# A change to a kernel

A Trainium2 kernel in raw Bass. Each change is traced through the code before it is run; then its result is given, and at the end why.

## The inputs

From the reference program:

~~~python
D_MODEL = 1024
BATCH = 1
SEQ = 256
DEPTH = 1
N_META = 16
GDN_HEADS = 8
GDN_DK = 128
GDN_DV = 128
CONV_WIDTH = 4
CHUNK = 64
ATT_HEADS = 8
ATT_KV_HEADS = 2
ATT_HD = 128
ATT_GROUP = ATT_HEADS // ATT_KV_HEADS
IDX_HEADS = 8
IDX_HD = 64
TOPK_MAX = 256
Q_BLOCK = 128
ROPE_THETA = 10000.0
D_FF = 4 * D_MODEL
EPS = 1e-6
GDN_QK_W = GDN_HEADS * GDN_DK
GDN_V_W = GDN_HEADS * GDN_DV
ATT_Q_W = ATT_HEADS * ATT_HD
ATT_KV_W = ATT_KV_HEADS * ATT_HD
SPLITS = (GDN_QK_W, GDN_QK_W, GDN_V_W, GDN_V_W, GDN_HEADS, GDN_HEADS,
          ATT_Q_W, ATT_KV_W, ATT_KV_W, IDX_HEADS * IDX_HD, IDX_HD, IDX_HEADS,
          D_MODEL, D_MODEL)
N_IN = sum(SPLITS)
DEPTH_2 = 2
N_A_LAYERS = DEPTH_2 // 2
N_B_LAYERS = DEPTH_2 - N_A_LAYERS
RET_HEADS = 4
RET_QK_DIM = D_MODEL // RET_HEADS
RET_V_DIM = 2 * RET_QK_DIM
RET_CHUNK = 128
DIFF_HEAD_DIM = 64
DIFF_HEADS = D_MODEL // (2 * DIFF_HEAD_DIM)
D_FF_2 = ((8 * D_MODEL // 3 + 127) // 128) * 128
CONV_WIDTH_2 = 3
ROPE_BASE = 10000.0
def setup_inputs(seed=0):
    out = dict(first_inputs(seed))
    for name, value in second_inputs(seed + 1).items():
        if name != "x":
            out[name + "_2"] = value
    return out
def setup_inputs(seed=0):
    import zlib
    import numpy as np
    out = dict(_drawn_inputs(seed))
    spreads = {}
    factors = {'post_mlp_norm': 2.693,
     'a_norm_post_2': 4.49,
     'kv_norm_2': 5.011,
     'b_norm_pre_2': 7.735,
     'b_norm_post_2': 63.671,
     'b_subln_2': 58.531,
     'ffn_norm_pre_2': 2.99,
     'ffn_norm_post_2': 4.402,
     'ffn_conv_b_2': 3.004}
    for name, (base, spread) in spreads.items():
        noise = np.random.default_rng([zlib.crc32(name.encode()), seed]).standard_normal(out[name].shape)
        drawn = base * np.exp(spread * noise) if base else spread * noise
        out[name] = __import__('jax').numpy.asarray(drawn.astype(out[name].dtype))
    for name, factor in factors.items():
        out[name] = (out[name] * factor).astype(out[name].dtype)
    return out
~~~

## The kernel

This version passes the check below. Parts that the changes do not touch are left out, as marked.

~~~python
import math
from contextlib import ExitStack
import numpy as np
import concourse.bass as bass
from concourse import mybir
F32 = mybir.dt.float32
F32R = mybir.dt.float32r
ALU = mybir.AluOpType
ACT = mybir.ActivationFunctionType
AX = mybir.AxisListType
P = 128
D = 1024
KT = D // P
NCOL = 256
META = 16
SEQ = 256
T1 = META + SEQ
H1 = 8
# ... lines 19 to 24 left out
FT2 = FF2 // P
LAMBDA_INIT = 0.8 - 0.6 * math.exp(-0.3)
BIG = 1e30
# ... lines 28 to 34 stand in the diff
for _name, _count in STREAM:
    FIRST[_name] = _at
    _at += _count
# ... lines 38 to 52 left out
CCOL = {}
_at = 0
for _name, _count in CONST1:
    CCOL[_name] = _at
# ... lines 57 to 60 left out
    CCOL[_name] = _at
# ... lines 62 to 66 left out
RETENTION = [("gate", 0), ("hi", 0), ("silu", 0), ("gate", 1), ("hi", 1), ("silu", 1), ("product", 0), ("readout", 0),
             ("gate", 2), ("hi", 2), ("silu", 2), ("product", 1), ("readout", 1), ("gate", 3), ("hi", 3), ("silu", 3),
             ("squares", 0), ("root", 0), ("product", 2), ("readout", 2), ("gate", 4), ("hi", 4), ("finish", 0),
             ("squares", 1), ("root", 1), ("product", 3), ("readout", 3), ("high", 0), ("gate", 5), ("hi", 5),
             ("low", 0), ("finish", 1), ("squares", 2), ("silu", 4), ("silu", 5), ("high", 1), ("gate", 6), ("hi", 6),
# ... lines 72 to 77 stand in the diff
        self.eng, self.sem, self.n = eng, sem, 0
    def link(self, ins):
        ins.then_inc(self.sem, 1)
        self.n = self.n + 1
        self.eng.wait_ge(self.sem, self.n)
def slots(eng, name, step, body=4, chain=None, links=0, lead=0):
    first, count = FIRST[name], dict(STREAM)[name]
# ... lines 85 to 88 left out
        before = chain.n if chain else 0
# ... lines 90 to 98 left out
def program(nc, stream, params, const1, const2, x_in, x_tok, gains, y_out):
    ctx = ExitStack()
    with ctx:
# ... lines 102 to 104 left out
        def at(name, off, shape, dt=F32):
            return nc.alloc_sbuf_tensor_at(name, shape, dt, offset=base + off)
# ... lines 107 to 118 left out
        eps = nxt("eps", [P, 2])
# ... lines 120 to 127 left out
        lamt = nxt("lamt", [P, 8])
# ... lines 129 to 134 left out
        rstd = nxt("rstd", [P, T1])
# ... lines 136 to 140 left out
        rhead = rstd[0:16]
        PC = -(-cursor[0] // 64) * 64
        c1 = at("c1", PC, [P, NC1])
# ... lines 144 to 147 left out
        B = HB + 8704
# ... lines 149 to 172 left out
        hf = at("hf", B + 96768, [P, 4, 2, SEQ])
# ... lines 174 to 206 left out
        rq = at("rq", B + 17408, [P, 8, SEQ])
        rk = at("rk", B + 25600, [P, 8, SEQ])
        rv = at("rv", B + 33792, [P, 2, 2048])
        rg = at("rg", B + 50176, [P, 16, SEQ])
        rp = at("rp", B + 66560, [P, 4, 384])
        ro = at("ro", B + 72704, [P, 16, SEQ])
# ... lines 213 to 225 left out
        x2hi = at("x2hi", B + 17408, [P, 8, SEQ], F32R)
        x2lo = at("x2lo", B + 25600, [P, 8, SEQ], F32R)
        dk = at("dk", B + 33792, [P, 8, SEQ])
        dq = at("dq", B + 41984, [P, 8, SEQ])
        dv = at("dv", B + 50176, [P, 2, 1024])
        lm2 = at("lm2", B + 58368, [P, 16, SEQ])
        am = at("am", B + 74752, [P, 8, SEQ])
        aT = at("aT", B + 84992, [P, 2, 2, P])
        lm2s = (at("lm2a", B + 100864, [P, 16, P]), lm2)
        ams = (at("ama", B + 109056, [P, 8, P]), am)
# ... lines 236 to 244 stand in the diff
        def sem(name):
            return ctx.enter_context(nc.semaphore(name))
        w_loaded = [sem(f"w_loaded{r}") for r in range(RAW_N)]
        hi_ready = sem("hi_ready")
        lo_ready = sem("lo_ready")
        slot_done = sem("slot_done")
        pair_free = [sem(f"pair_free{n}") for n in range(2)]
# ... lines 252 to 265 left out
        def S(name):
            if name not in named:
                named[name] = sem(name)
            return named[name]
        filled = [0] * 4
        USE = {}
        def use(bank, *names):
            for name in names:
                filled[bank] += 1
                USE[name] = (bank, filled[bank], 0)
# ... lines 276 to 284 left out
        def fill(name, it=0):
            bank, n, per = USE[name]
            if n > 1 or per:
                nc.tensor.wait_ge(aux_free[bank], n - 1 + it * per)
            return AUX[bank]
        def is_full(ins, name):
            ins.then_inc(aux_full[USE[name][0]], 1)
        def full(eng, name, it=0):
            bank, n, per = USE[name]
            eng.wait_ge(aux_full[bank], n + it * per)
            return AUX[bank]
        def is_free(ins, name):
            ins.then_inc(aux_free[USE[name][0]], 1)
        def pcol(name, n=0, count=1):
            return par[:, PCOL[name] + n:PCOL[name] + n + count]
        def pdyn(name, n, count=1):
# ... lines 301 to 305 left out
        ident = cst("ident")
# ... lines 307 to 327 left out
        for hh in range(16):
# ... lines 329 to 382 left out
        for hh in range(4):
            use(hh, f"rs{hh}")
        for hh in range(5):
# ... lines 386 to 390 left out
        use_turn("ffn0")
        use_turn("diff")
        for n in range(4):
# ... lines 394 to 407 stand in the diff
                return
            nc.scalar.wait_ge(w_loaded[s0 % 4], 16 * (s0 // 4 + 1) + 16 * it)
            if s0 >= RAW_N:
                nc.scalar.wait_ge(slot_done, s0 - RAW_N + 1 + 4 * it)
            nc.scalar.copy(whi[:, s0 % 4], raw[:, s0 % 4]).then_inc(hi_ready, 1)
        def load_lo(s0, it):
            if s0 >= NSLOT:
                return
            nc.vector.wait_ge(hi_ready, s0 + 1 + 4 * it)
            nc.vector.tensor_tensor(wlo[:, s0 % 4], raw[:, s0 % 4], whi[:, s0 % 4].bitcast(F32),
                                    ALU.subtract).then_inc(lo_ready, 1)
        def slot_in(s0, it):
            nc.tensor.wait_ge(lo_ready, s0 + 1 + 4 * it)
        def pair_in(u0, it, per):
            if u0 >= 2:
                nc.tensor.wait_ge(pair_free[u0 % 2], u0 // 2 + it * per)
        def mm3(out, s0, kt, cols, hi, lo, start, stop, swap=False):
# ... lines 425 to 432 left out
        def feature_slot(s0, pair, hi, lo, ready=None, pace=2):
            T = hi.shape[-1]
            step = pace if ready else KT
            for k1 in range(0, KT, step):
                if ready:
                    nc.tensor.wait_ge(S(ready), k1 // step + 1)
                for t in range(2):
                    for kt in range(k1, k1 + step):
                        ins = mm3(PS[pair][:, t, 0:T], s0, kt, slice(t * P, t * P + P), hi[:, kt], lo[:, kt], kt == 0,
                                  kt == KT - 1)
            return ins
        def token_slot(s0, out, hi, lo, cols, m, t0):
            for kt in range(KT):
                ins = mm3(out, s0, kt, cols, hi[:, kt, t0:t0 + m], lo[:, kt, t0:t0 + m], kt == 0, kt == KT - 1,
                          swap=True)
            return ins
# ... lines 449 to 455 stand in the diff
        for name, count in STREAM:
            pair_first[name] = n
            n += count // GROUP.get(name, 1)
        def pe_layer(name, hi, lo, body=4, lead=0, ready=None, pace=2, pre=None):
            def step(s0, it, j):
                u0 = pair_first[name] + j
                slot_in(s0, it)
                pair_in(u0, it, body // 2)
                feature_slot(s0, u0 % 2, hi, lo, ready=ready if j == 0 else None, pace=pace).then_inc(slot_done, 1)
# ... lines 465 to 476 stand in the diff
                    pair_in(u, 0, 0)
                end = min(4 * g + 4, kts)
                pe.wait_ge(S(ready), count(end))
                wh, wl = quarters(whi, s), quarters(wlo, s)
                for c in range(2):
                    for kt in range(4 * g, end):
                        xh, xl = (a[:, kt, c * P:c * P + P] for a in (hi, lo))
                        for n, (a, b) in enumerate(((xh, wh), (xh, wl), (xl, wh))):
                            ins = nc.tensor.matmul(PS[u % 2][:, c], a, b[:, kt - 4 * g], start=kt == 0 and n == 0,
# ... lines 486 to 491 stand in the diff
            for c in range(2):
                for b in range(4):
                    pe.wait_ge(S("h_" + tag), 4 * c + b + 1)
                    for q in range(2):
                        kt = 2 * b + q
# ... lines 497 to 502 left out
        def pe_spread(name):
            nc.tensor.wait_ge(S("r_" + name), 1)
            b = fill("rstd_" + name)
            for c in range(2):
                ins = nc.tensor.matmul(b[:, c * P:c * P + P], rcol[:, c:c + 1].to_broadcast([P, P]), ident, start=True,
                                       stop=True)
            is_full(ins, "rstd_" + name)
# ... lines 510 to 514 left out
        def bc(a, n):
            return a.unsqueeze(1).to_broadcast([a.shape[0], n, a.shape[1]])
        def wide(a, w):
            return a.rearrange("p (n w) -> p n w", w=w)
        def after(eng, name, it=0):
            bank, n, per = USE[name]
            eng.wait_ge(aux_free[bank], n + it * per)
        def pair_done(eng, u):
            eng.wait_ge(pair_free[u % 2], u // 2 + 1)
# ... lines 524 to 564 left out
        def pool_body(pool, own):
# ... lines 566 to 594 left out
            for k in range(2):
                def tail(s0, it, j):
# ... lines 597 to 604 left out
                    nc.gpsimd.tensor_tensor(flo[:, bass.ds(j + 4 * it, 1)], fu[:, s0 % 2].unsqueeze(1),
                                            fhi[:, bass.ds(j + 4 * it, 1)].bitcast(F32), ALU.subtract).then_inc(S("f_lo"), 1)
# ... lines 607 to 609 left out
                if k == 0:
                    pool.wait_ge(S("ndlo"), 1)
                    pool_gain(pool, "do")
        def act_pre(act, own, pre):
            for b in range(4):
                k = full(act, f"turn_{pre}{b}")
                for q in range(2):
                    kt = 2 * b + q
                    ins = nc.scalar.activation(xhi[:, kt, 0:SEQ], k[:, q * SEQ:q * SEQ + SEQ], ACT.Copy,
                                               scale=pcol(PRE_GAIN[pre], kt))
# ... lines 620 to 623 left out
            nc.scalar.activation(rcol[:], s2[:], ACT.Sqrt, scale=1.0 / D, bias=eps[:, 0:1]).then_inc(S("root_" + pre), 1)
# ... lines 625 to 632 left out
        def act_high_mix(act):
            for c in range(4):
                act.wait_ge(S("xf_mix"), c + 1)
                a = slice(2 * c, 2 * c + 2)
                nc.scalar.copy(xhi[:, a], xf[:, a]).then_inc(S("xhi_mix"), 1)
        def act_layer_out(act, own, name, pre=None):
# ... lines 639 to 647 stand in the diff
                        else:
                            act.wait_ge(S("tile_" + tag), half + 1)
                        n = 2 * half + c
                        nc.scalar.activation(junk[:, c * 512:c * 512 + 512], PS[u % 2][:, c], ACT.Square, accum_out=ss[:, n:n + 1])\
                            .then_inc(S("ss_" + tag), 1)
                        if half:
                            act.wait_ge(S("ss_" + tag), n + 1)
                            nc.scalar.activation(rc[:, c:c + 1], ss[:, n:n + 1], ACT.Sqrt, scale=1.0 / D,
                                                 bias=bs[:, c:c + 1]).then_inc(S("root_" + tag), 1)
# ... lines 657 to 663 left out
        def act_body(act, own):
            act.wait_ge(set_up, 1)
            nc.scalar.activation(gtmp[:, 2, 0, 1:2], eps[:, 0:1], ACT.Sqrt)
            for c in range(4):
# ... lines 668 to 670 left out
                nc.scalar.activation(sq[:, a], h[:, a], ACT.Square).then_inc(S("sq_mix"), 1)
# ... lines 672 to 677 left out
            act.wait_ge(slot_done, 1)
            nc.scalar.copy(ik[:], PS[0][:, 0, 0:T1])
            nc.scalar.copy(smf[0:24], PS[0][0:24, 1, 0:T1]).then_inc(pair_free[0], 1)
            load_hi(3, 0)
            act.wait_ge(par_in, 16)
            def conv(s0, it, j):
# ... lines 684 to 687 left out
                for t in range(2):
                    col = (2 * j + t) * 4 + 3 + it * 32
                    ins = nc.scalar.activation(ctmp[:, u0 % 2, t], PS[u0 % 2][:, t, 0:T1], ACT.Copy,
                                               scale=pdyn("conv", col))
# ... lines 692 to 793 left out
        def pv_count(t, hh):
            return t * 6 + (hh // 4) * 3 + hh % 4 + 1
# ... lines 796 to 859 left out
        def act_head_squares(act, tag, g):
            after(act, f"o2_{g}" if tag == "ng" else f"dp1_{g}")
            src, squares, _, _ = HEADS[tag]
            a = slice(4 * g, 4 * g + 4)
            nc.scalar.activation(squares[:, a], src[:, a], ACT.Square).then_inc(S(tag + "sq"), 1)
        def head_norm_act(act, tag):
            src, _, hi, _ = HEADS[tag]
            act_head_root(act, tag + "sum", 8, SEQ, 1.0 / P)
            for n in range(4):
                after(act, f"{tag}{n}")
                a = slice(2 * n, 2 * n + 2)
                nc.scalar.copy(hi[:, a], src[:, a]).then_inc(S(tag + "hi"), 1)
        def act_second(act, own):
# ... lines 873 to 877 left out
            def values(s0, it, j):
                u0 = pair_first["rv"] + j
                act.wait_ge(slot_done, s0 + 1 + 4 * it)
                for c in range(2):
                    ins = nc.scalar.activation(rv[:, c, bass.ds(j * NCOL + 4 * NCOL * it, NCOL)],
                                               PS[u0 % 2][:, c, 0:NCOL], ACT.Copy, scale=rcol[:, c:c + 1])
                ins.then_inc(pair_free[u0 % 2], 1)
                load_hi(s0 + 3, it)
# ... lines 886 to 888 left out
            def silu(j):
                pair_done(act, pair_first["rg"] + j)
                g = rg[:, 2 * j:2 * j + 2]
                nc.scalar.activation(g, g, ACT.Silu).then_inc(S("rg"), 1)
# ... lines 893 to 906 left out
            def high(hh):
                a = slice(4 * hh, 4 * hh + 4)
                act.wait_ge(S("ro_done"), hh + 1)
                nc.scalar.copy(rhi[:, a], ro[:, a]).then_inc(S("rhi"), 1)
            todo = {"hi": slot_hi, "silu": silu, "readout": readout, "root": root, "high": high}
            for name, n in RETENTION:
                if name in todo:
# ... lines 914 to 932 stand in the diff
                    act.wait_ge(S("rmax2"), 2 * n + t + 1)
                    for q in range(4 * n, 4 * n + 4):
# ... lines 935 to 973 stand in the diff
            def high(q, row, n0, it):
                act.wait_ge(S("f_prod"), n0 + 1 + 4 * it)
                nc.scalar.copy(fhi[:, row], fu[:, q].unsqueeze(1)).then_inc(S("f_hi"), 1)
            def conv(s0, it, j):
# ... lines 978 to 982 left out
                act.wait_ge(pair_free[u0 % 2], u0 // 2 + 1 + 2 * it)
                if n0 >= 2:
                    act.wait_ge(S("f_prod"), n0 - 1 + 4 * it)
                for t in range(2):
                    ins = nc.scalar.activation(ft[:, p, t], fy[:, p, t], ACT.Identity,
                                               scale=pdyn(f"f_conv{k}", (t * FT2 + j) * 3 + 2 + 12 * it),
                                               bias=pdyn(f"f_bias{k}", t * FT2 + j + 4 * it))
# ... lines 990 to 999 left out
        def dve_mix(dve, own):
            for n in range(2):
                dve.wait_ge(S("sq_mix"), 2 * n + 2)
                a, b = slice(4 * n, 4 * n + 2), slice(4 * n + 2, 4 * n + 4)
                nc.vector.tensor_tensor(sq[:, a], sq[:, a], sq[:, b], ALU.add).then_inc(S("sum_mix"), 1)
# ... lines 1005 to 1020 left out
                    scaled(c + 1)
                low(c)
# ... lines 1023 to 1031 stand in the diff
                        dve.wait_ge(S("ht_in"), 16)
                    for c in range(2):
                        dve.wait_ge(S("ss_" + tag), 2 * half + c + 1)
                        ins = nc.vector.tensor_tensor(yt[:, c, a], PS[u % 2][:, c], gp[:, a], ALU.mult)
                        if c:
                            ins.then_inc(pair_free[u % 2], 1)
# ... lines 1038 to 1040 left out
                        if half:
                            dve.wait_ge(S("root_" + tag), c + 1)
                            own.link(nc.vector.reciprocal(rc[:, c:c + 1], rc[:, c:c + 1]))
                            for b in range(4):
                                f = slice(256 * b, 256 * b + 256)
                                nc.vector.scalar_tensor_tensor(ht[:, c, f], yt[:, c, f], rc[:, c:c + 1], ht[:, c, f],
                                                               ALU.mult, ALU.add).then_inc(S("h_" + tag), 1)
# ... lines 1048 to 1051 left out
            for b in range(4):
                dve.wait_ge(S("xhi_" + pre), b + 1)
                k = AUX[USE[f"turn_{pre}{b}"][0]]
                for q in range(2):
                    kt = 2 * b + q
# ... lines 1057 to 1061 left out
            nc.vector.reciprocal(rcol[:], rcol[:]).then_inc(S("r_" + pre), 1)
            if pre != "diff":
                dve.wait_ge(S("xlo_" + pre), KT)
# ... lines 1065 to 1375 left out
        def dve_second(dve, own):
# ... lines 1377 to 1398 left out
            def gate(j):
                s, u = FIRST["rg"] + j, pair_first["rg"] + j
                dve.wait_ge(slot_done, s + 1)
                nc.vector.tensor_tensor(rg[:, 2 * j:2 * j + 2], PS[u % 2][:, :, 0:SEQ], bc(rstd[:, 0:SEQ], 2),
                                        ALU.mult).then_inc(pair_free[u % 2], 1)
                if j < 3:
                    load_lo(s + 3, 0)
            def finish(hh):
# ... lines 1407 to 1410 left out
                dve.wait_ge(S("rg"), 2 * hh + 2)
                nc.vector.tensor_tensor(ro[:, a], ro[:, a], rg[:, a], ALU.mult).then_inc(S("ro_done"), 1)
# ... lines 1413 to 1419 left out
                if name in todo:
                    todo[name](n)
# ... lines 1422 to 1450 stand in the diff
                    for c in range(2):
                        name = f"ds{t}_{n}_{c}"
                        b = full(dve, name)
                        is_free(nc.vector.scalar_tensor_tensor(lm2s[t][:, 4 * n + c:4 * n + c + 3:2, 0:W],
                                                               wide(b[:], SEQ)[:, :, 0:W], 64 ** -0.5, bc(past, 2),
                                                               ALU.mult, ALU.add), name)
                    for c in range(2):
# ... lines 1458 to 1468 stand in the diff
                                                     lamt[:, 4:5], None, ALU.mult))
                    for hh in (2 * n, 2 * n + 1):
                        ins = nc.vector.tensor_scalar(lm2s[t][:, 2 * hh + 1, 0:W], lm2s[t][:, 2 * hh + 1, 0:W],
                                                      dinv2[:, t, hh:hh + 1], None, ALU.mult)
                    own.link(ins)
                    for hh in (2 * n, 2 * n + 1):
# ... lines 1475 to 1484 stand in the diff
                p = s0 % 2
                dve.wait_ge(slot_done, s0 + 1 + 4 * it)
                nc.vector.tensor_tensor(fy[:, p], PS[u0 % 2][:, :, 0:SEQ], bc(rstd[:, 0:SEQ], 2), ALU.mult)\
                    .then_inc(pair_free[u0 % 2], 1)
# ... lines 1489 to 1503 left out
        def pe_norm_mix(pe):
            b = fill("norm_mix")
            keep_warm("small", 10)
            for kt in (0, 1, 4, 5):
                if kt % 4 == 0:
                    pe.wait_ge(S("sum_mix"), kt // 4 + 1)
# ... lines 1510 to 1808 left out
        def pe_head_sums(pe, name, parts, T, heads):
            b = fill(name)
            n = 0
            for src, sem_name, count in parts:
                for hh in range(8):
                    if count:
                        pe.wait_ge(S(sem_name), count)
# ... lines 1816 to 1822 left out
        def pe_head_norm(pe, tag, layer):
            pe_head_sums(pe, tag + "sum", ((HEADS[tag][1], tag + "sq", None),), SEQ, 8)
            keep_warm(layer, 8)
            pe.wait_ge(S(tag + "r"), 1)
            for n in range(4):
                b = fill(f"{tag}{n}")
                for q in range(2):
                    ins = nc.tensor.matmul(b[:, q * SEQ:(q + 1) * SEQ],
                                           ident[0:8, 2 * n + q:2 * n + q + 1].to_broadcast([8, P]), rhead[0:8, 0:SEQ],
                                           start=True, stop=True)
                is_full(ins, f"{tag}{n}")
            keep_warm(layer, 6)
        def pe_token_slot(name, s0, it, j, hi, lo):
            u0 = pair_first[name] + j
            slot_in(s0, it)
            pair_in(u0, it, 2)
            for c in range(2):
                ins = token_slot(s0, PS[u0 % 2][:, c, 0:NCOL], hi, lo, slice(0, NCOL), P, c * P)
            ins.then_inc(slot_done, 1)
        def pe_tokens(pe, name, hi, lo):
            slots(pe, name, lambda s0, it, j: pe_token_slot(name, s0, it, j, hi, lo))
        def pe_second(pe):
            x_hi, x_lo = xhi[:, :, 0:SEQ], xlo[:, :, 0:SEQ]
            pe_layer("rq", x_hi, x_lo, ready="xlo_ret", pace=1, pre="ret")
# ... lines 1847 to 1859 left out
            def gate(j):
# ... lines 1861 to 1863 left out
                feature_slot(s, u % 2, x_hi, x_lo).then_inc(slot_done, 1)
            def product(hh):
                after(pe, f"rs{hh}")
                for e in range(2):
                    b = fill(f"ro{hh}_{e}")
                    for q in range(2):
                        a = slice((4 * hh + 2 * e + q) * P, (4 * hh + 2 * e + q + 1) * P)
                        lo = slice(q * SEQ, q * SEQ + P)
                        up = slice(q * SEQ + P, (q + 1) * SEQ)
# ... lines 1873 to 1885 left out
                if name in todo:
                    todo[name](n)
            pe_post_layer(pe, "ro", rhi, rlo, "rlo", 16, lambda end: end // 4)
# ... lines 1889 to 1900 stand in the diff
                        b = fill(f"ds{t}_{n}_{c}")
                        r = slice(64 * c, 64 * c + 64)
                        for q in range(2):
# ... lines 1904 to 1919 stand in the diff
                        for c in range(1 + t):
                            ins = nc.tensor.matmul(b[:, (g % 4) * P:(g % 4) * P + P], dv[:, c, g * P:g * P + P],
                                                   aT[:, g % 2, c], start=c == 0, stop=c == t)
                        if g % 4 == 3:
# ... lines 1924 to 1931 stand in the diff
            pe_layer(f"fu{k}", xhi[:, :, 0:SEQ], xlo[:, :, 0:SEQ], lead=2, ready=f"xlo_ffn{k}", pace=1, pre=f"ffn{k}")
            pe_post_layer(pe, f"fd{k}", fhi, flo, "f_lo", FT2, lambda end: FT2 * k + end)
# ... lines 1934 to 1952 left out
def slots_of(w):
    k, n = w.shape
    if k % D:
        w = np.concatenate([w, np.zeros((-k % D, n), w.dtype)])
        k = w.shape[0]
    return w.reshape(k // D, KT, P, n // NCOL, NCOL).transpose(3, 0, 2, 1, 4).reshape(-1, P, KT, NCOL)
# ... lines 1959 to 1964 stand in the diff
def constants():
    f = np.float32
    i = np.arange(P)
    same16 = (i[:, None] // 16) == (i[None, :] // 16)
    up = i[:, None] <= i[None, :]
    c = {"ident": np.eye(P), "window": np.tile(np.arange(32) == 15, (P, 1)), "upper": up, "upper16": up & same16, "ones16": same16,
         "spread": (i[:, None] == i[None, :] % 16), "head": i[:, None] // 16 == np.arange(8)[None, :]}
# ... lines 1972 to 1978 left out
    for tag, dim in (("a", 128), ("i", 64)):
# ... lines 1980 to 1983 left out
        for m in range(P):
            lo = m % dim < dim // 2
# ... lines 1986 to 1997 left out
    return (np.concatenate([np.asarray(c[n], f) for n, _ in CONST1], 1),
            np.concatenate([np.asarray(c[n], f) for n, _ in CONST2], 1))
def laid_out(v):
    w = v["w_in"][0]
    at = np.cumsum([0, 1024, 1024, 1024, 1024, 8, 8, 1024, 256, 256, 512, 64, 8, 1024, 1024])
# ... lines 2003 to 2005 left out
    kv = v["w_kv_2"]
    parts = {"small": small, "qkv": w[:, 0:3072], "iq": iq, "av": av, "ak": ak, "aq": aq, "z": gz, "ga": gate_a,
# ... lines 2008 to 2020 stand in the diff
        assert s.shape[0] == count, (name, s.shape, count)
        made.append(s)
    cols = {"pre_mix": tiles_of(v["pre_mix_norm"][0]),
# ... lines 2024 to 2026 left out
            "kv": tiles_of(v["kv_norm_2"]), "b_pre": tiles_of(v["b_norm_pre_2"][0]),
            "subln": tiles_of(v["b_subln_2"][0]),
            "alog": np.tile(v["a_log"][0][None], (P, 1)), "dtb": np.tile(v["dt_bias"][0][None], (P, 1)),
            "lam": np.tile(v["b_lambda_2"][0].reshape(1, 256), (P, 1))}
# ... lines 2031 to 2034 left out
    c1, c2 = constants()
# ... lines 2036 to 2038 left out
    return {"gains": np.tile(np.stack(post)[:, None], (1, P, 1)),
# ... lines 2040 to 2053 left out
~~~

## The check

Each version is built for the chip and then run in the instruction-level simulator with its race detector on. The run must end, and the outputs must be finite and agree with the reference within bounds. A version can fail by a data race, a semaphore race, a deadlock, NaN or inf, wrong values, a read of memory that it has not written, or a refusal by the build. The simulator fills memory that was never written with NaN and refuses most reads of bytes that still belong to an earlier tile. The race detector takes semaphore waits and drains, with what follows from them, as order. Queue order serves between TensorE's matmuls and transposes, except in the row-tile case below; on another engine it does not order a compute instruction's write after an earlier compute instruction's read, whatever the distance. It also counts as data races, when nothing orders them, two engines on one PSUM bank and 32-partition quadrant, reads included; two matmuls from different row tiles of one tiling mode into one bank and quadrant; and two Pool instructions in which different Q7 cores both read or both write the same 16 partitions, the cores being counted from each operand's start partition. A wait on an engine's compute instruction covers its earlier compute instructions. Most reads of SBUF or PSUM bytes last written under another tensor's name are refused, padding included.

## Change 1, to the kernel above

~~~diff
--- before.py
+++ after.py
@@ -28,7 +28,7 @@
 TAKEN = -3e38
 STREAM = [("small", 1), ("qkv", 12), ("iq", 2), ("av", 1), ("ak", 1), ("aq", 4), ("gb", 4), ("z", 4),
           ("ga", 4), ("wbd", 4), ("wbg", 4), ("wout", 4), ("up", 16), ("down", 16), ("rq", 4), ("rk", 4),
-          ("rv", 8), ("rg", 8), ("ro", 8), ("fu0", 22), ("fd0", 12), ("dk", 4), ("dq", 4), ("dv", 4),
+          ("rv", 8), ("rg", 8), ("ro", 8), ("fu0", 22), ("fd0", 12), ("dkq", 8), ("dv", 4),
           ("do", 4), ("fu1", 22), ("fd1", 12)]
 FIRST = {}
 _at = 0
@@ -72,6 +72,8 @@
              ("low", 1), ("root", 2), ("squares", 3), ("finish", 2), ("gate", 7), ("hi", 7), ("root", 3), ("silu", 6),
              ("silu", 7), ("high", 2), ("finish", 3), ("low", 2), ("high", 3), ("low", 3)]
 GATE_SLOTS = [(name, j) for name in ("gb", "z", "ga") for j in range(4)]
+DIFF = [("dk", 0), ("dk", 1), ("dk", 2), ("dq", 0), ("dq", 1), ("dq", 2), ("dk", 3), ("dq", 3)]
+HEAD_STEPS = [(t, 2 * n + q) for n in range(4) for t in range(2) for q in range(2)]
 CHUNKS = [(META, P), (META + P, P), (0, META)]
 class Chain:
     def __init__(self, eng, sem):
@@ -236,9 +238,9 @@
         dstat = at("dstat", B + 113152, [P, 4, 2, 16])
         dmax, dsum, dinv, dinv2 = (dstat[:, n] for n in range(4))
         do = at("do", B + 17408, [P, 8, SEQ])
-        dsq = at("dsq", B + 92672, [P, 8, SEQ])
-        dhi = at("dhi", B + 76288, [P, 8, SEQ], F32R)
-        dlo = at("dlo", B + 84480, [P, 8, SEQ], F32R)
+        dsq = at("dsq", B + 25600, [P, 8, SEQ])
+        dhi = at("dhi", B + 33792, [P, 8, SEQ], F32R)
+        dlo = at("dlo", B + 41984, [P, 8, SEQ], F32R)
         HEADS = {"ng": (og, gsq, ghi, glo), "nd": (do, dsq, dhi, dlo)}
         PS = [ctx.enter_context(nc.psum_tensor(f"lin{n}", [P, 2, 512], F32)) for n in range(2)]
         AUX = [ctx.enter_context(nc.psum_tensor(f"aux{n}", [P, 512], F32)) for n in range(4)]
@@ -394,14 +396,15 @@
             for t in range(2):
                 for c in range(2):
                     use(2 * t + c, f"ds{t}_{n}_{c}")
-        for t in range(2):
-            for hh in range(H1):
+        for n in range(4):
+            for t, hh in HEAD_STEPS[4 * n:4 * n + 4]:
                 use(hh % 2, f"dt{t}_{hh}")
                 if hh % 4 == 3:
-                    use(2 + hh // 4, f"dp{t}_{hh // 4}")
-        use(0, "ndsum")
-        for n in range(4):
-            use((n + 1) % 4, f"nd{n}")
+                    use(2 + t, f"dp{t}_{hh // 4}")
+            if n % 2:
+                use(n // 2, f"ndsum{n // 2}")
+                for k in (n - 1, n):
+                    use(1 - n // 2, f"nd{k}")
         use_turn("ffn1")
         def load_hi(s0, it):
             if s0 >= NSLOT:
@@ -449,7 +452,7 @@
         POST = {"wout": "postmix", "down": "postmlp", "ro": "postret", "do": "postdiff", "fd0": "postffn0",
                 "fd1": "postffn1"}
         PRE_GAIN = {"mlp": "pre_mlp", "ret": "a_pre", "ffn0": "f_pre0", "diff": "kv", "ffn1": "f_pre1"}
-        LAYER_OF = {"mlp": "up", "ret": "rq", "ffn0": "fu0", "diff": "dk", "ffn1": "fu1"}
+        LAYER_OF = {"mlp": "up", "ret": "rq", "ffn0": "fu0", "diff": "dkq", "ffn1": "fu1"}
         GROUP = {"wout": 2, "down": 8, "ro": 4, "do": 2, "fd0": 6, "fd1": 6}
         pair_first = {}
         n = 0
@@ -465,12 +468,17 @@
                 if pre and j == 0:
                     pe_spread(pre)
             slots(nc.tensor, name, step, body, lead=lead)
+        def part_of(name, j):
+            if name == "do":
+                return j % 2, j // 2
+            return j // GROUP[name], j % GROUP[name]
         def quarters(w, s0):
             return w[:, s0 % 4].rearrange("p (k a) n -> p k (a n)", a=2)
-        def pe_post_layer(pe, name, hi, lo, ready, kts, count):
+        def pe_post_layer(pe, name, hi, lo, ready, kts, count, between=None):
             tag, group = POST[name], GROUP[name]
             for j in range(dict(STREAM)[name]):
-                s, g, half = FIRST[name] + j, j % group, j // group
+                s = FIRST[name] + j
+                half, g = part_of(name, j)
                 u = pair_first[name] + half
                 slot_in(s, 0)
                 if g == 0:
@@ -486,6 +494,8 @@
                                                    stop=kt == kts - 1 and n == 2)
                     if c == 0 and g == group - 1:
                         ins.then_inc(S("tile_" + tag), 1)
+                    if c == 0 and between:
+                        between(j)
                 ins.then_inc(slot_done, 1)
         def pe_turn(pe, tag, pre):
             banks = [fill(f"turn_{pre}{b}") for b in range(4)]
@@ -639,9 +649,10 @@
             tag, group, count = POST[name], GROUP[name], dict(STREAM)[name]
             nc.scalar.activation(gtmp[:, 2, 0, 1:2], eps[:, 0:1], ACT.Sqrt)
             for j in range(count):
-                s, half = FIRST[name] + j, j // group
+                s = FIRST[name] + j
+                half, g = part_of(name, j)
                 u = pair_first[name] + half
-                if j % group == group - 1:
+                if g == group - 1:
                     for c in range(2):
                         if c:
                             act.wait_ge(slot_done, s + 1)
@@ -914,19 +925,11 @@
                     todo[name](n)
             act_layer_out(act, own, "ro", "ffn0")
             act_ffn(act, own, 0)
-            for j in range(4):
-                s = FIRST["dk"] + j
-                if j == 2:
-                    for b in range(4):
-                        after(act, f"turn_diff{b}")
-                    for kt in range(KT):
-                        ins = nc.scalar.activation(x2hi[:, kt], hf[:, kt // 2, kt % 2], ACT.Copy, scale=pcol("b_pre", kt))
-                    ins.then_inc(S("x2hi"), 1)
-                load_hi(s + 3, 0)
-            act.wait_ge(S("lam"), 1)
-            nc.scalar.activation(lamt[:, 2:4], lamt[:, 0:2], ACT.Exp).then_inc(S("lam_exp"), 1)
-            for j in range(4):
-                load_hi(FIRST["dq"] + j + 3, 0)
+            for b in range(4):
+                after(act, f"turn_diff{b}")
+            for kt in range(KT):
+                nc.scalar.activation(x2hi[:, kt], hf[:, kt // 2, kt % 2], ACT.Copy, scale=pcol("b_pre", kt))\
+                    .then_inc(S("x2hi"), 1)
             def exponentials(n):
                 for t in range(2):
                     W = P + t * P
@@ -935,39 +938,65 @@
                         ins = nc.scalar.activation(lm2s[t][:, q, 0:W], lm2s[t][:, q, 0:W], ACT.Exp,
                                                    bias=dmax[:, t, q:q + 1], accum_out=dsum[:, t, q:q + 1])
                     ins.then_inc(S("exp2"), 1)
-            for j in range(4):
+            def values(j):
                 s, u = FIRST["dv"] + j, pair_first["dv"] + j
                 act.wait_ge(slot_done, s + 1)
                 for c in range(2):
                     ins = nc.scalar.activation(dv[:, c, j * NCOL:(j + 1) * NCOL], PS[u % 2][:, c, 0:NCOL], ACT.Copy,
                                                scale=rcol[:, c:c + 1])
                 ins.then_inc(pair_free[u % 2], 1)
-                if j < 3:
-                    load_hi(s + 3, 0)
-                if j:
-                    exponentials(j - 1)
+                load_hi(s + 3, 0)
+            def turned(n):
+                for t, hh in HEAD_STEPS[4 * n:4 * n + 4]:
+                    W = P + t * P
+                    b = full(act, f"dt{t}_{hh}")
+                    k = HEAD_STEPS.index((t, hh))
+                    if k >= 2:
+                        weighted_sum_done(act, k - 2)
+                    is_free(nc.scalar.copy(aT[:, hh % 2, 0:1 + t], wide(b[:, 0:W], P)), f"dt{t}_{hh}")
+            def heads_out(g):
+                for t in range(2):
+                    b = full(act, f"dp{t}_{g}")
+                    is_free(nc.scalar.copy(do[:, 4 * g:4 * g + 4, t * P:t * P + P], wide(b[:], P)), f"dp{t}_{g}")
+                for t in range(2):
+                    after(act, f"dp{t}_{g}")
+                a = slice(4 * g, 4 * g + 4)
+                nc.scalar.activation(dsq[:, a], do[:, a], ACT.Square).then_inc(S("ndsq"), 1)
+            def heads_root(g):
+                pair_done(act, pair_first["dkq"] + 7)
+                b = full(act, f"ndsum{g}")
+                if g:
+                    for n in (0, 1):
+                        full(act, f"nd{n}")
+                is_free(nc.scalar.activation(rhead[0:4, 0:SEQ], b[0:4, 0:SEQ], ACT.Sqrt, scale=1.0 / P,
+                                             bias=eps[0:4, 0:1]), f"ndsum{g}")
+            def heads_high(g):
+                for n in (2 * g, 2 * g + 1):
+                    after(act, f"nd{n}")
+                    a = slice(2 * n, 2 * n + 2)
+                    nc.scalar.copy(dhi[:, a], do[:, a]).then_inc(S("ndhi"), 1)
+            for j in range(8):
+                load_hi(FIRST["dkq"] + j + 3, 0)
+                if j == 1:
+                    act.wait_ge(S("lam"), 1)
+                    nc.scalar.activation(lamt[:, 2:4], lamt[:, 0:2], ACT.Exp).then_inc(S("lam_exp"), 1)
+                if j >= 5:
+                    exponentials(j - 5)
+            values(0)
             exponentials(3)
-            for t in range(2):
-                W = P + t * P
-                for hh in range(H1 + 1):
-                    if hh < H1:
-                        b = full(act, f"dt{t}_{hh}")
-                        if hh >= 2 or t:
-                            done = hh - 2 if hh >= 2 else hh + 6
-                            if done % 4 == 3:
-                                full(act, f"dp{t if hh >= 2 else t - 1}_{done // 4}")
-                            else:
-                                act.wait_ge(S("dp_mm"), pv_count(t if hh >= 2 else t - 1, done))
-                        is_free(nc.scalar.copy(aT[:, hh % 2, 0:1 + t], wide(b[:, 0:W], P)), f"dt{t}_{hh}")
-                    if hh % 4 == 0 and hh:
-                        g = hh // 4 - 1
-                        b = full(act, f"dp{t}_{g}")
-                        is_free(nc.scalar.copy(do[:, 4 * g:4 * g + 4, t * P:t * P + P], wide(b[:], P)), f"dp{t}_{g}")
-                        if t:
-                            act_head_squares(act, "nd", g)
-                if t == 0:
-                    load_hi(FIRST["dv"] + 6, 0)
-            head_norm_act(act, "nd")
+            values(1)
+            turned(0)
+            values(2)
+            turned(1)
+            heads_out(0)
+            heads_root(0)
+            values(3)
+            turned(2)
+            heads_high(0)
+            turned(3)
+            heads_out(1)
+            heads_root(1)
+            heads_high(1)
             act_layer_out(act, own, "do", "ffn1")
             act_ffn(act, own, 1)
         def act_ffn(act, own, k):
@@ -1023,9 +1052,10 @@
         def dve_layer_out(dve, own, name, pre=None):
             tag, group, count = POST[name], GROUP[name], dict(STREAM)[name]
             for j in range(count):
-                s, half = FIRST[name] + j, j // group
+                s = FIRST[name] + j
+                half, g = part_of(name, j)
                 u = pair_first[name] + half
-                if j % group == group - 1:
+                if g == group - 1:
                     a = slice(half * 512, half * 512 + 512)
                     if half == 0:
                         dve.wait_ge(S("gain_" + tag), 16)
@@ -1422,29 +1452,15 @@
             dve.wait_ge(lo_ready, FIRST["ro"] + 3)
             dve_layer_out(dve, own, "ro", "ffn0")
             dve_ffn(dve, own, 0)
-            for name, dst in (("dk", dk), ("dq", dq)):
-                for j in range(4):
-                    s, u = FIRST[name] + j, pair_first[name] + j
-                    if name == "dk" and j == 2:
-                        dve.wait_ge(S("x2hi"), 1)
-                        for kt in range(KT):
-                            ins = nc.vector.scalar_tensor_tensor(x2lo[:, kt], hf[:, kt // 2, kt % 2], pcol("b_pre", kt),
-                                                                 x2hi[:, kt].bitcast(F32), ALU.mult, ALU.subtract)
-                        ins.then_inc(S("x2lo"), 1)
-                    dve.wait_ge(slot_done, s + 1)
-                    nc.vector.tensor_tensor(dst[:, 2 * j:2 * j + 2], PS[u % 2][:, :, 0:SEQ], bc(rstd[:, 0:SEQ], 2),
-                                            ALU.mult).then_inc(pair_free[u % 2], 1)
-                    load_lo(s + 3, 0)
-                if name == "dk":
-                    for n in range(2):
-                        own.link(nc.vector.tensor_tensor(am[:, n, 0:64], pcol("lam", 128 * n, 64),
-                                                         pcol("lam", 128 * n + 64, 64), ALU.mult))
-                    nc.vector.tensor_reduce(lamt[:, 0:2].unsqueeze(2), am[:, 0:2, 0:64], AX.X, ALU.add)\
-                        .then_inc(S("lam"), 1)
-            dve.wait_ge(S("lam_exp"), 1)
-            own.link(nc.vector.scalar_tensor_tensor(lamt[:, 4:5], lamt[:, 2:3], LAMBDA_INIT, lamt[:, 3:4], ALU.add,
-                                                    ALU.subtract))
-            for n in range(4):
+            def project(k):
+                name, j = DIFF[k]
+                dst = dk if name == "dk" else dq
+                s, u = FIRST["dkq"] + k, pair_first["dkq"] + k
+                dve.wait_ge(slot_done, s + 1)
+                nc.vector.tensor_tensor(dst[:, 2 * j:2 * j + 2], PS[u % 2][:, :, 0:SEQ], bc(rstd[:, 0:SEQ], 2),
+                                        ALU.mult).then_inc(pair_free[u % 2], 1)
+                load_lo(s + 3, 0)
+            def masked(n):
                 for t in range(2):
                     W = P + t * P
                     past = cst("past2", t=c2, lo=t * SEQ, n=W)
@@ -1458,11 +1474,9 @@
                         after(dve, f"ds{t}_{n}_{c}")
                     nc.vector.tensor_reduce(dmax[:, t, 4 * n:4 * n + 4].unsqueeze(2), lm2s[t][:, 4 * n:4 * n + 4, 0:W],
                                             AX.X, ALU.max, negate=True).then_inc(S("rmax2"), 1)
-                if n < 3:
-                    load_lo(FIRST["dv"] + n + 3, 0)
-            for t in range(2):
-                W = P + t * P
-                for n in range(4):
+            def difference(n):
+                for t in range(2):
+                    W = P + t * P
                     dve.wait_ge(S("exp2"), 2 * n + t + 1)
                     own.link(nc.vector.reciprocal(dinv[:, t, 4 * n:4 * n + 4], dsum[:, t, 4 * n:4 * n + 4]))
                     own.link(nc.vector.tensor_scalar(dinv2[:, t, 2 * n:2 * n + 2], dinv[:, t, 4 * n + 1:4 * n + 4:2],
@@ -1475,10 +1489,66 @@
                         nc.vector.scalar_tensor_tensor(ams[t][:, hh, 0:W], lm2s[t][:, 2 * hh, 0:W],
                                                        dinv[:, t, 2 * hh:2 * hh + 1], lm2s[t][:, 2 * hh + 1, 0:W],
                                                        ALU.mult, ALU.subtract).then_inc(S("am"), 1)
+            def heads_norm(g):
+                a = slice(4 * g, 4 * g + 4)
+                dve.wait_ge(S("ndsq"), g + 1)
+                own.link(nc.vector.tensor_scalar(do[:, a], do[:, a], pcol("subln"), 1.0 - LAMBDA_INIT, ALU.mult, ALU.mult))
+                after(dve, f"ndsum{g}")
+                nc.vector.reciprocal(rhead[0:4, 0:SEQ], rhead[0:4, 0:SEQ]).then_inc(S("ndr"), 1)
+            def heads_low(g):
+                for n in (2 * g, 2 * g + 1):
+                    a = slice(2 * n, 2 * n + 2)
+                    b = full(dve, f"nd{n}")
+                    is_free(nc.vector.tensor_tensor(do[:, a], do[:, a], wide(b[:], SEQ), ALU.mult), f"nd{n}")
+                for n in (2 * g, 2 * g + 1):
+                    a = slice(2 * n, 2 * n + 2)
+                    dve.wait_ge(S("ndhi"), n + 1)
+                    nc.vector.tensor_tensor(dlo[:, a], do[:, a], dhi[:, a].bitcast(F32), ALU.subtract)\
+                        .then_inc(S("ndlo"), 1)
+            for k in range(2):
+                project(k)
+            for n in range(2):
+                own.link(nc.vector.tensor_tensor(am[:, n, 0:64], pcol("lam", 128 * n, 64), pcol("lam", 128 * n + 64, 64),
+                                                 ALU.mult))
+            nc.vector.tensor_reduce(lamt[:, 0:2].unsqueeze(2), am[:, 0:2, 0:64], AX.X, ALU.add).then_inc(S("lam"), 1)
+            for kt in range(KT):
+                dve.wait_ge(S("x2hi"), kt + 1)
+                ins = nc.vector.scalar_tensor_tensor(x2lo[:, kt], hf[:, kt // 2, kt % 2], pcol("b_pre", kt),
+                                                     x2hi[:, kt].bitcast(F32), ALU.mult, ALU.subtract)
+            ins.then_inc(S("x2lo"), 1)
+            project(2)
+            project(3)
+            dve.wait_ge(S("lam_exp"), 1)
+            own.link(nc.vector.scalar_tensor_tensor(lamt[:, 4:5], lamt[:, 2:3], LAMBDA_INIT, lamt[:, 3:4], ALU.add,
+                                                    ALU.subtract))
+            project(4)
+            masked(0)
+            project(5)
+            masked(1)
+            project(6)
+            difference(0)
+            masked(2)
+            project(7)
+            difference(1)
+            load_lo(FIRST["dv"] + 3, 0)
+            masked(3)
+            difference(2)
+            load_lo(FIRST["dv"] + 4, 0)
+            difference(3)
+            load_lo(FIRST["dv"] + 5, 0)
+            heads_norm(0)
             load_lo(FIRST["dv"] + 6, 0)
-            dve_head_norm(dve, own, "nd", "subln")
+            heads_low(0)
+            heads_norm(1)
+            heads_low(1)
             dve_layer_out(dve, own, "do", "ffn1")
             dve_ffn(dve, own, 1)
+        def weighted_sum_done(eng, k):
+            t, hh = HEAD_STEPS[k]
+            if hh % 4 == 3:
+                full(eng, f"dp{t}_{hh // 4}")
+            else:
+                eng.wait_ge(S("dp_mm"), sum(h % 4 != 3 for _, h in HEAD_STEPS[:k + 1]))
         def dve_ffn(dve, own, k):
             def conv(s0, it, j):
                 u0 = pair_first[f"fu{k}"] + j
@@ -1889,12 +1959,17 @@
             pe_turn(pe, "postret", "ffn0")
             pe_ffn(pe, 0)
             pe_turn(pe, "postffn0", "diff")
-            pe_layer("dk", x_hi, x_lo, ready="xlo_diff", pace=1, pre="diff")
-            pe.wait_ge(S("x2lo"), 1)
-            pe_layer("dq", x2hi, x2lo)
-            for n in range(4):
-                pe_token_slot("dv", FIRST["dv"] + n, 0, n, x_hi, x_lo)
-                pair_done(pe, pair_first["dq"] + n)
+            def project(k):
+                s, u = FIRST["dkq"] + k, pair_first["dkq"] + k
+                slot_in(s, 0)
+                pair_in(u, 0, 0)
+                hi, lo = (x_hi, x_lo) if DIFF[k][0] == "dk" else (x2hi, x2lo)
+                if k == 3:
+                    pe.wait_ge(S("x2lo"), 1)
+                feature_slot(s, u % 2, hi, lo, ready=None if k else "xlo_diff", pace=1).then_inc(slot_done, 1)
+            def scores(n):
+                for name in ("dk", "dq"):
+                    pair_done(pe, pair_first["dkq"] + DIFF.index((name, n)))
                 for t in range(2):
                     W = P + t * P
                     for c in range(2):
@@ -1904,16 +1979,17 @@
                             ins = nc.tensor.matmul(b[:, q * SEQ:q * SEQ + W], dq[r, 2 * n + q, t * P:t * P + P],
                                                    dk[r, 2 * n + q, 0:W], start=True, stop=True)
                         is_full(ins, f"ds{t}_{n}_{c}")
-            for t in range(2):
-                for hh in range(H1 + 1):
-                    if hh < H1:
-                        pe.wait_ge(S("am"), t * H1 + hh + 1)
+            def weighted(n):
+                for k in range(4 * n, 4 * n + 5):
+                    if k < 4 * n + 4:
+                        t, hh = HEAD_STEPS[k]
+                        pe.wait_ge(S("am"), k + 1)
                         b = fill(f"dt{t}_{hh}")
                         for c in range(1 + t):
                             ins = nc.tensor.transpose(b[:, c * P:c * P + P], ams[t][:, hh, c * P:c * P + P], ident)
                         is_full(ins, f"dt{t}_{hh}")
-                    if hh:
-                        g = hh - 1
+                    if k > 4 * n:
+                        t, g = HEAD_STEPS[k - 1]
                         after(pe, f"dt{t}_{g}")
                         name = f"dp{t}_{g // 4}"
                         b = fill(name) if g % 4 == 0 else AUX[USE[name][0]]
@@ -1924,8 +2000,51 @@
                             is_full(ins, name)
                         else:
                             ins.then_inc(S("dp_mm"), 1)
-            pe_head_norm(pe, "nd", "do")
-            pe_post_layer(pe, "do", dhi, dlo, "ndlo", KT, lambda end: end // 2)
+            def heads_sum(g):
+                pe.wait_ge(S("ndsq"), g + 1)
+                b = fill(f"ndsum{g}")
+                for q in range(4):
+                    a = CCOL["window"] + 15 - q
+                    ins = nc.tensor.matmul(b[0:4, 0:SEQ], c1[:, a:a + 4], dsq[:, 4 * g + q], start=q == 0, stop=q == 3)
+                is_full(ins, f"ndsum{g}")
+            def heads_spread(g):
+                pe.wait_ge(S("ndr"), g + 1)
+                for n in (2 * g, 2 * g + 1):
+                    b = fill(f"nd{n}")
+                    for q in range(2):
+                        r = 2 * (n % 2) + q
+                        ins = nc.tensor.matmul(b[:, q * SEQ:(q + 1) * SEQ], ident[0:4, r:r + 1].to_broadcast([4, P]),
+                                               rhead[0:4, 0:SEQ], start=True, stop=True)
+                    is_full(ins, f"nd{n}")
+            def values(j):
+                pe_token_slot("dv", FIRST["dv"] + j, 0, j, x_hi, x_lo)
+            def between(j):
+                if j == 0:
+                    heads_sum(1)
+                if j == 1:
+                    heads_spread(1)
+            project(0)
+            pe_spread("diff")
+            for k in range(1, 5):
+                project(k)
+            scores(0)
+            project(5)
+            scores(1)
+            project(6)
+            project(7)
+            scores(2)
+            values(0)
+            scores(3)
+            values(1)
+            weighted(0)
+            values(2)
+            weighted(1)
+            values(3)
+            heads_sum(0)
+            weighted(2)
+            heads_spread(0)
+            weighted(3)
+            pe_post_layer(pe, "do", dhi, dlo, "ndlo", KT, lambda end: end // 2, between)
             pe_turn(pe, "postdiff", "ffn1")
             pe_ffn(pe, 1)
         def pe_ffn(pe, k):
@@ -1959,6 +2078,11 @@
 def halves_of(w):
     w = np.concatenate([w, np.zeros((-w.shape[0] % 512, D), w.dtype)])
     return w.reshape(-1, 4, P, 2, 512).transpose(3, 0, 2, 1, 4).reshape(-1, P, KT, NCOL)
+def mixed_of(k, q):
+    s = {"dk": slots_of(k), "dq": slots_of(q)}
+    return np.stack([s[name][j] for name, j in DIFF])
+def turned_halves_of(w):
+    return halves_of(w).reshape(2, 2, P, KT, NCOL).transpose(1, 0, 2, 3, 4).reshape(-1, P, KT, NCOL)
 def pairs_of(w):
     g, u = w[:, :FF2].reshape(D, FT2, P), w[:, FF2:].reshape(D, FT2, P)
     return slots_of(np.stack([g, u], 2).reshape(D, 2 * FF2))
@@ -2008,13 +2132,17 @@
              "gb": gate_b, "wbd": v["w_branch_dsa"][0], "wbg": v["w_branch_gdn"][0], "wout": v["w_out"][0],
              "up": v["w_up"][0], "down": v["w_down"][0], "rq": ain[:, 0:1024], "rk": ain[:, 1024:2048],
              "rv": ain[:, 2048:4096], "rg": ain[:, 4096:6144], "ro": v["a_w_out_2"][0],
-             "fd0": v["ffn_w_down_2"][0], "fd1": v["ffn_w_down_2"][1], "dk": kv[:, 0:1024], "dv": kv[:, 1024:2048],
-             "dq": v["b_w_q_2"][0], "do": v["b_w_out_2"][0]}
+             "fd0": v["ffn_w_down_2"][0], "fd1": v["ffn_w_down_2"][1], "dv": kv[:, 1024:2048],
+             "do": v["b_w_out_2"][0]}
     made = []
     for name, count in STREAM:
         if name[:2] == "fu":
             s = pairs_of(v["ffn_w_up_2"][int(name[2])])
-        elif name in ("wout", "down", "ro", "do", "fd0", "fd1"):
+        elif name == "dkq":
+            s = mixed_of(kv[:, 0:1024], v["b_w_q_2"][0])
+        elif name == "do":
+            s = turned_halves_of(parts[name])
+        elif name in ("wout", "down", "ro", "fd0", "fd1"):
             s = halves_of(parts[name])
         else:
             s = slots_of(parts[name])
~~~

### Trace

1. The diff in order.
- `STREAM`: `dk` and `dq` merge into `dkq` (8 slots); `DIFF` and `HEAD_STEPS` are added.
- `dsq`, `dhi`, `dlo` move to B+25600, B+33792 and B+41984.
- AUX bank turns: `dt`, `dp`, `ndsum0/1` and `nd0..3` are registered in a new order.
- `LAYER_OF`, `part_of` and `pe_post_layer(between=)`: slot order of `do`.
- ACT: `x2hi` earlier with 8 increments; new `values`, `turned`, `heads_out`, `heads_root`, `heads_high`.
- DVE: `project`, `masked`, `difference`, `heads_norm`, `heads_low`; after them `weighted_sum_done`, which ACT's `turned` calls.
- PE: `project`, `scores`, `weighted`, `heads_sum`, `heads_spread`, `values`, `between`.
- Host: `mixed_of`, `turned_halves_of`, `laid_out`.

2. Stream counts. `dkq` holds 8 slots where `dk` and `dq` held 4 + 4, so every later `FIRST` and `pair_first` keeps its value. `mixed_of` stacks dk0, dk1, dk2, dq0, dq1, dq2, dk3, dq3, which is `DIFF`. For `do`, `halves_of` gives (half, group) as 00, 01, 10, 11, and the transpose gives 00, 10, 01, 11. `part_of` returns (j % 2, j // 2): (0,0), (1,0), (0,1), (1,1). Those agree.

3. Do the moved buffers overwrite live bytes? `do` (B+17408) lies on `x2hi` and `dsq` (B+25600) on `x2lo`, both 8192 bytes. Their last PE read is `project(7)`. ACT reaches `heads_out(0)` after `values(0)`, which waits `slot_done` for dv0, issued on PE after `project(7)`; a wait covers earlier PE work. `dhi` lies on `dk` and `dlo` on `dq`, last read by `scores(3)`. ACT writes `dhi` after `values(3)`, whose slot follows `scores(3)`; DVE writes `dlo` after `S("ndhi")`. The overlaps are ordered.

4. `hf` covers B+96768 to B+104960 and `lm2a` starts at B+100864, so DVE's first `masked(0)` write overlaps `hf`, which DVE read for `x2lo`. Queue order does not suffice there. The `own.link` on `lamt[:, 4:5]`, after `x2lo` and before `masked(0)`, waits on a later DVE instruction and so covers those reads. ACT's reads of `hf` are covered by `dve.wait_ge(S("x2hi"), kt + 1)` up to 8.

5. `rhead` is `rstd[0:16]`. Could `heads_root(0)` overwrite it under a DVE read? The last reader is `project(7)`, and `pair_done(act, pair_first["dkq"] + 7)` waits for it. This one is ordered.

6. Handshake of the projections, with F = `FIRST["dkq"]`. ACT does x2hi, load_hi(F+3), load_hi(F+4), then waits `lam`. DVE `project(0)` needs hi of F+3 and `project(1)` hi of F+4, both issued earlier, and then raises `lam`. PE `project(3)` waits `x2lo`, which DVE makes before its own `project(2)`. Middle trip: ACT j = 5 issues load_hi(F+8) before `exponentials(0)`; DVE `project(5)` needs F+8 and follows `masked(0)`. Last: ACT j = 7 issues F+10 before `exponentials(2)`, and DVE `project(7)` needs it after `masked(2)`, whose `scores(2)` follows PE `project(7)`. `load_lo(dv+3)` needs `values(0)`, which ACT reaches once `masked(2)` is done. No circle arises here.

7. Weighted sums for n = 0. `difference(0)` raises `am` in the order (0,0), (0,1), (1,0), (1,1), the order of `HEAD_STEPS`. PE at k = 2 transposes step 2 and then multiplies step 1; ACT's copy for k = 2 waits for step 0's product, issued at k = 1. `weighted_sum_done` counts `dp_mm` over heads with h % 4 != 3 and uses `full` on `dp` otherwise. The handshake turns.

8. AUX turns are where the order of registration matters, since `fill` waits `aux_free[bank] >= n - 1` with n fixed by `use`. Counting turns after the `ds` ones:
- n = 0, 1, bank 0: dt0_0, dt1_0, dt0_2, dt1_2 (turns 1 to 4). Bank 1: dt0_1, dt1_1, dt0_3, dt1_3 (turns 1 to 4).
- n = 1 also runs `use(n // 2, f"ndsum{n // 2}")`, ndsum0 as bank 0 turn 5, and `use(1 - n // 2, f"nd{k}")` for k = 0, 1, so nd0 and nd1 are bank 1 turns 5 and 6.
- n = 2: dt0_4 is bank 0 turn 6, dt0_5 is bank 1 turn 7, dt1_4 is bank 0 turn 7, dt1_5 is bank 1 turn 8.

9. Does PE issue its fills in that order? Its program reads `heads_sum(0)`, `weighted(2)`, `heads_spread(0)`, `weighted(3)`. Bank 0: ndsum0 (turn 5), then dt0_4 (turn 6), which waits for ACT's `heads_root(0)` to free ndsum0. ACT runs that before `turned(2)`, so this passes. Bank 1 differs: inside `weighted(2)`, k = 9 is (0,5), and `fill("dt0_5")` asks for six frees beyond the `ds` ones. Four exist, from dt0_1, dt1_1, dt0_3 and dt1_3.

10. Can the missing two arrive otherwise? They are the frees of nd0 and nd1, made in DVE's `heads_low(0)` by `is_free(..., f"nd{n}")` after `full(dve, f"nd{n}")`. That `full` is raised only by `is_full(ins, f"nd{n}")` in `heads_spread(0)`, which stands after `weighted(2)` in PE's own program. PE's wait therefore depends on work behind it in the same stream. `aux_free[1]` has no other increment here: ACT's later frees on bank 1 need dt0_5 itself or ndsum1.

11. What stops around it: DVE waits in `full(dve, "nd0")`. ACT passes `values(3)` (its slot was issued before `heads_sum(0)`), copies dt0_4 in `turned(2)`, and waits in `full(act, "dt0_5")`. PE stays on `aux_free[1]`. No timing alters this, because the counts are fixed.

12. Remaining places, briefly. `heads_sum` writes b[0:4] from four window columns, and ACT reads the same four partitions. `heads_spread` uses ident rows 0 to 3, matching the four heads. `heads_norm(0)` scales `do` after `ndsq`, so ACT's squares have read it. In the second half, nd2 and nd3 follow dt0_6 and dt1_6 on bank 0, and ndsum1 follows dt1_7 on bank 1, in agreement with `between`; but PE never gets there.

13. Weighing. The aliasing and the semaphore counts before that point are ordered by printed waits. The turn order of bank 1 contradicts PE's program order on every schedule: dt0_5 is registered behind nd0 and nd1 yet filled before them. The forecast is that PE, ACT and DVE stop in `weighted(2)` and the run does not end.

Verdict before the run: it deadlocks (chance of passing: 3 in 100).

### Result

The version deadlocked.

~~~text
DeadlockException: Deadlock detected!
simulate(): machine quiescent with 12 timeline(s) still parked — deadlock:
  Core 0: PE waits for ACT, ACT waits for PE.
  The program has branches, so an instruction said to be still to come may never run.
  Core 0: PE is stuck at I-11324 (Matmult, kernel.py:1989): aux_free1 (Sem114) is 77 and must be >= 79. ACT I-2082 (TensorCopy, kernel.py:956) would add 1, but comes 1 instruction after I-2081, where ACT is stuck; 7 more instructions would add to it.
  Core 0: ACT is stuck at I-2081 (EventSemaphore, just before kernel.py:956): aux_full1 (Sem110) is 77 and must be >= 80. PE I-11324 (Matmult, kernel.py:1989) would add 1, but PE is stuck at it; 7 more instructions would add to it.
  Core 0: PL is stuck at I-450 (DMACopy, kernel.py:574): ndlo (Sem146) is 0 and must be >= 1. DVE I-4346 (TensorTensor, kernel.py:1506) would add 1, but come
~~~

## Trying a fix

Steps 9 and 10 found it: PE, filling dt0_5, needs aux_free1 at 79 but has 77, the absent frees being nd0 and nd1. ACT's aux_full1, 77 of 80, is dt0_5's turn. Registering nd0 and nd1 after the third dt group matches PE's order and keeps the interleaving.

~~~diff
--- before.py
+++ after.py
@@ -404,6 +404,7 @@
             if n % 2:
                 use(n // 2, f"ndsum{n // 2}")
-                for k in (n - 1, n):
-                    use(1 - n // 2, f"nd{k}")
+            if n >= 2:
+                for k in (2 * n - 4, 2 * n - 3):
+                    use(3 - n, f"nd{k}")
         use_turn("ffn1")
         def load_hi(s0, it):
~~~

Bank 1 now runs dt0_5, dt1_5, nd0, nd1, dt0_7, dt1_7, ndsum1, and bank 0 keeps ndsum0 before dt0_4; both match PE's fills, so dt0_5 needs only 77 frees. Turn totals are unchanged. The risk is hidden later work: Pool starts the gain load at the first ndlo, now before weighted(3) has finished, and the placement of that buffer is left out. The printed buffers appear ordered. Chance of passing: 77 in 100.

The patched version passed the check.

The pass confirms that bank 1's registered order now matches PE's fills through to the end of the run; no chip ran it. The patch cures the fault, adds no wait and gives up none of the change's interleaving. The forecast puts Pool's gain load "before weighted(3) has finished", but the first `ndlo` fixes neither order: the printed lines only allow them to overlap. The check reported no race there. No other printed place needs mending.

## Why change 1 failed

`use` numbers the fills of an AUX bank, and `fill` waits for `aux_free[bank]` to reach n - 1, so PE must fill a bank in the order registered. Before the change nd0 to nd3 were registered after the last `dt` and `dp` turns, and PE ran `pe_head_norm` after its weighted sums, so the two orders agreed. A chip would hang too, since these are real semaphore waits with fixed counts.

The trace in hindsight. The forecast was right. Steps 8 to 10 decided it and hold. Step 11's places for PE and ACT are confirmed by the message; its place for DVE, `full(dve, "nd0")`, fits Pool's wait for `ndlo`, but the message breaks off before naming it.

The failing run could not test what lies behind the stop, among it the writes of `dhi` and `dlo` in step 3 and the second-half turns in step 12. The patched version runs through them and passed, in agreement with both steps. It also passed the overlaps in steps 3 to 5 and the handshakes in steps 6 and 7, which that patch leaves as they were.

To carry over. When a change reorders fills of shared PSUM banks whose waits are numbered at registration, list for each bank the registered order and the producing engine's program order, and check that they match turn by turn.
